# A change to a kernel

A Trainium2 kernel in raw Bass. Each change is traced through the code before it is run; then its result is given, and at the end why.

## The inputs

From the reference program:

~~~python
D_MODEL = 1024
BATCH = 1
SEQ = 512
DEPTH = 2
GRID_W = 64
CTX_LEN = 256
N_HEADS = 8
QK_NOPE = 64
QK_ROPE = 32
V_HEAD = 64
Q_LORA = 384
KV_LORA = 256
W_ATTN_IN = Q_LORA + KV_LORA + QK_ROPE
ATTN_SCALE = 1.0 / math.sqrt(QK_NOPE + QK_ROPE)
Q_BLOCK = 128
ROPE_THETA = 10000.0
FOURIER_GROUPS = 6
FOURIER_GROUP_W = 64
W_FOURIER = FOURIER_GROUPS * FOURIER_GROUP_W
SSM_GROUP_W = 16
SSM_GROUPS = 24
SSM_STATE = 64
W_SSM = SSM_GROUPS * SSM_GROUP_W
W_IN = W_ATTN_IN + W_FOURIER + W_SSM
N_BRANCH = 3
D_FF = 4 * D_MODEL
EPS = 1e-6
kernel_name = "hybrid_mla_fnet_s5_prefix_block"
~~~

The reference program's inputs, by name, type and shape:

~~~text
x: float32 [1, 512, 1024]
c: float32 [1, 1024]
ctx: float32 [1, 256, 1024]
c_ctx: float32 [1024]
ada_w: float32 [2, 1024, 6144]
ada_b: float32 [2, 6144]
ln1: float32 [2, 1024]
ln2: float32 [2, 1024]
w_in: float32 [2, 1024, 1440]
q_norm: float32 [2, 384]
w_uq: float32 [2, 384, 768]
kv_norm: float32 [2, 256]
w_ukv: float32 [2, 256, 1024]
ssm_a_re: float32 [2, 2, 24, 64]
ssm_a_im: float32 [2, 2, 24, 64]
ssm_log_step: float32 [2, 2, 24]
ssm_b_re: float32 [2, 2, 24, 64, 16]
ssm_b_im: float32 [2, 2, 24, 64, 16]
ssm_c_re: float32 [2, 2, 24, 16, 64]
ssm_c_im: float32 [2, 2, 24, 16, 64]
ssm_d: float32 [2, 384]
w_glu: float32 [2, 384, 384]
b_glu: float32 [2, 384]
w_br_attn: float32 [2, 512, 1024]
w_br_fourier: float32 [2, 384, 1024]
w_br_ssm: float32 [2, 384, 1024]
w_gate: float32 [2, 1024, 3072]
b_gate: float32 [2, 3072]
w_out: float32 [2, 1024, 1024]
w_mlp1: float32 [2, 1024, 4096]
w_mlp2: float32 [2, 4096, 1024]
final_norm: float32 [1024]
~~~

## The kernel

This version passes the check below. Parts that the changes do not touch are left out, as marked.

~~~python
from contextlib import ExitStack
import numpy as np
import concourse.bass as bass
from concourse import mybir
F32 = mybir.dt.float32
F32R = mybir.dt.float32r
ALU = mybir.AluOpType
ACT = mybir.ActivationFunctionType
AXX = mybir.AxisListType.X
P = 128
D = 1024
KD = D // P
LAT, CTX = 512, 256
TOK = LAT + CTX
DEPTH = 2
HEADS = 8
NOPE, ROPE, VH = 64, 32, 64
QL, KVL = 384, 256
KQ, KKV = QL // P, KVL // P
SCALE = 1.0 / float(np.sqrt(NOPE + ROPE))
GROUPS, GP, NS = 24, 16, 64
# ... lines 22 to 27 stand in the diff
RAW_SLOTS, W_SLOTS = 2, 4
ADA_TILES = 48
ADA_PAIRS = ADA_TILES // 8
ADA_AT = ((0, 3, 4, 6), (6, 8, 9, 10))
class Signal:
    def __init__(self, sem, book):
        self.sem, self.book, self.new = sem, book, {}
        self.n, self.body, self.turns = 0, None, 1
    def mark(self, key, by=1):
        self.n += by
        self.new[key] = (self.n, self.body)
        return by
    def at(self, key, turn=0):
        n, body = self.book.get(key, (1, None))
        if body is not None:
            n = turn * self.book["loop", body] + n
        return n
    def start_loop(self, name):
        self.body, self.first = name, self.n
    def end_loop(self, turns):
        k = self.n - self.first
        self.new["loop", self.body] = k
        self.n += (turns - 1) * k
        self.body = None
def build(nc, A, out, book):
    ctx = ExitStack()
    with ctx:
        BASE = 16512
        CONST, RING = BASE, BASE + 8192
        HREG = RING + (RAW_SLOTS + 2 * W_SLOTS) * KD * P * 4
        REST = HREG + 2 * KD * TOK * 4
        def at(name, off, shape, dt=F32):
            return nc.alloc_sbuf_tensor_at(name, shape, dt, offset=off)
# ... lines 61 to 70 left out
        ones = const("ones", [P, P])
# ... lines 72 to 83 left out
        eps_col = const("eps_col", [P, 1])
        a8r = const("a8r", [P, DEPTH, 2, GROUPS])
        a8i = const("a8i", [P, DEPTH, 2, GROUPS])
        sc_t1 = const("sc_t1", [P, 2, GROUPS])
        sc_t2 = const("sc_t2", [P, 2, GROUPS])
# ... lines 89 to 95 left out
        hh = at("hh", HREG, [P, KD, TOK], F32R)
        hl = at("hl", HREG + KD * TOK * 4, [P, KD, TOK], F32R)
        def rest(name, off, shape, dt=F32):
            return at(name, REST + off, shape, dt)
        zq = rest("zq", 0, [P, KQ, TOK])
        zkv = rest("zkv", 9216, [P, KKV, TOK])
        kk = rest("kk", 15360, [P, 2, TOK])
        zf = rest("zf", 21504, [P, 3, TOK])
        of = rest("of", 21504, [P, 3, TOK])
        zs = rest("zs", 30720, [P, 3, CH, NC])
        us = rest("us", 39936, [P, GROUPS, NC])
        osm = rest("osm", 39936, [P, 3, TOK])
        snat = rest("snat", 49152, [P, 2, GROUPS, NC])
        yp = rest("yp", 49152, [P, 3, TOK])
        yg = rest("yg", 58368, [P, 3, TOK])
        ss = rest("ss", 67584, [P, NC + 1, 2, GROUPS])
        bint = rest("bint", 89088, [P, GROUPS, 2, P])
        cout = rest("cout", 89088, [P, 2, GROUPS, P])
        toep = rest("toep", 67584, [P, GROUPS, P])
# ... lines 115 to 130 stand in the diff
        gt = rest("gt", 24576, [P, 2, TOK])
        acc = rest("acc", 30720, [P, TOK])
        tmp = rest("tmp", 33792, [P, TOK])
# ... lines 134 to 137 left out
        x = rest("x", 49152, [P, KD, TOK])
        nt = rest("nt", 0, [P, 2, TOK])
        sqt = rest("sqt", 6144, [P, 2, TOK])
# ... lines 141 to 146 stand in the diff
        ms = rest("ms", 79872, [P, 2, TOK])
        xo = rest("xo", 73728, [P, KD, LAT])
        t1 = rest("t1", 0, [P, 3072])
        t2 = rest("t2", 12288, [P, 3072])
        bin_ = rest("bin", 24576, [P, 2, GROUPS, CH, GP])
        binT = rest("binT", 49152, [P, GROUPS, 2, P])
        cz = rest("cz", 73728, [P, 2, 12, 15, GP])
        b_in = rest("b_in", 96768, [P, 2, GROUPS, GP])
        c_in = rest("c_in", 99840, [P, 2, GROUPS, GP])
        bb = rest("bb", 102912, [P, 2, GROUPS, GP])
        pw8 = rest("pw8", 105984, [P, CH + 1, 2, GROUPS])
        p_in = rest("p_in", 107712, [P, CH, 2, GROUPS])
# ... lines 159 to 165 stand in the diff
        def dram(name, shape):
            return nc.dram_tensor(name, shape, F32, kind="Internal").ap()
        bin_d = dram("bin_d", (DEPTH, P, GROUPS * 2 * P))
        cout_d = dram("cout_d", (DEPTH, P, GROUPS * 2 * P))
        toep_d = dram("toep_d", (DEPTH, P, GROUPS, P))
        zs_d = dram("zs_d", (DEPTH, 3, P, TOK))
        y_d = dram("y_d", (DEPTH, GROUPS, GP, CH, NC))
        x_d = dram("x_d", (P, KD, TOK))
        signals = []
        def signal(name):
            signals.append(Signal(ctx.enter_context(nc.semaphore(name)), book.setdefault(name, {})))
            signals[-1].name = name
# ... lines 178 to 184 stand in the diff
        silu_ready = signal("silu_ready")
        w_turn = signal("w_turn")
# ... lines 187 to 193 stand in the diff
        prep_act = signal("prep_act")
        prep_dve = signal("prep_dve")
        prep_pe = signal("prep_pe")
# ... lines 197 to 203 left out
        rstd_ready = signal("rstd_ready")
# ... lines 205 to 207 left out
        in_act = signal("in_act")
        in_dve = signal("in_dve")
        ropes = signal("ropes")
        sn_sq = signal("sn_sq")
        sn_used = signal("sn_used")
        sn_root = signal("sn_root")
        sn_scale = signal("sn_scale")
        dft_in = signal("dft_in")
        fr_a = signal("fr_a")
        fr_pq = signal("fr_pq")
        fr_b = signal("fr_b")
        fr_evac = signal("fr_evac")
        zs_stored = signal("zs_stored")
        us_in = signal("us_in")
        bint_in = signal("bint_in")
        cout_in = signal("cout_in")
# ... lines 224 to 226 left out
        bu_act = signal("bu_act")
        bu_dve = signal("bu_dve")
        scan = signal("scan")
        snat_act = signal("snat_act")
        snat_dve = signal("snat_dve")
        y_done = signal("y_done")
        y_evac = signal("y_evac")
# ... lines 234 to 239 left out
        os_ready = signal("os_ready")
# ... lines 241 to 273 left out
        def pair(p, n):
            return ps[:, p % 4, 0:n]
        def spans(n):
            return [(0, 512)] + ([(512, 768)] if n > 512 else [])
        def product(pe, p, w, kts, xh, xl, n, first, last):
            ins = None
            for i, (kw, kx) in enumerate(kts):
                for j, (ww, xx) in enumerate(((whi, xh), (whi, xl), (wlo, xh))):
                    for a, b in spans(n):
                        ins = pe.matmul(ps[:, p % 4, a:b], ww[:, w % W_SLOTS, kw * P:(kw + 1) * P],
                                        xx[:, kx, a:b], start=(first and i == 0 and j == 0),
                                        stop=(last and i == len(kts) - 1 and j == 2))
            return ins
        def wait_w(pe, t):
            pe.wait_ge(w_split.sem, 2 * (t + 1))
        def pe_rms(pe, key, n):
            for k in range(KD):
                pe.wait_ge(sq_ready.sem, sq_ready.at((key, k)))
                for a, b in spans(n):
                    ins = pe.matmul(ps[:, 3, a:b], ones[:, :], sqt[:, k % 2, a:b], start=(k == 0), stop=(k == KD - 1))
                ins.then_inc(sq_used.sem, sq_used.mark((key, k)))
        def pe_ada(pe, first, turns):
            o = ps[:, 3, 0:DEPTH * ADA_TILES * 2].rearrange("p (a b c) -> p a b c", b=8, c=2)
# ... lines 297 to 308 stand in the diff
                        ins = pe.matmul(o[:, i, 4 * j + q, :], ada_rows[:, j, q * P:(q + 1) * P], ident[0:2, 0:2],
                                        start=True, stop=True, skip_group_check=True)
                    ins.then_inc(ada_turned.sem, 1)
# ... lines 312 to 318 stand in the diff
        def pe_layer(pe, l):
            n = TOK if l == 0 else LAT
# ... lines 321 to 392 stand in the diff
                if o == 2:
                    pe.wait_ge(glu_sig.sem, glu_sig.at((l, 0)))
                for k in range(3):
                    for a, b in spans(TOK):
                        ins = pe.matmul(ps[:, o % 2, a:b], wglu[:, k, o * P:o * P + P], yg[:, k, a:b],
                                        start=(k == 0), stop=(k == 2))
# ... lines 399 to 405 stand in the diff
                    pe.wait_ge(ol_ready.sem, ol_ready.at((l, h2 - 1)))
                for j in range(2):
                    for k in range(KQ):
                        for a, b in spans(n):
                            ins = pe.matmul(ps[:, j, a:b], pw[:, (j * KQ + k) * P:(j * KQ + k + 1) * P], zq[:, k, a:b],
                                            start=(k == 0), stop=(k == KQ - 1))
# ... lines 412 to 417 left out
                for b in range(TOK // P):
                    for k in range(KKV):
                        ins = pe.matmul(ps[:, 3, b * P:b * P + P], zkv[:, k, b * P:b * P + P],
                                        pw[:, (8 + k) * P:(9 + k) * P], start=(k == 0), stop=(k == KKV - 1),
                                        skip_group_check=True)
                ins.then_inc(v_done.sem, v_done.mark((l, h2)))
                pe.wait_ge(ropes.sem, ropes.at(("q", l, h2, 1, 2)))
# ... lines 425 to 457 left out
            for m in range(KD):
                t = t0 + N_IN + 5 * m
                seq = 6 * m
                full = [(k, k) for k in range(KD)]
# ... lines 462 to 505 left out
            with pe.Fori(0, QUARTERS) as i:
# ... lines 507 to 514 left out
                for m in range(KD):
# ... lines 516 to 520 left out
                    product(pe, m, KD + m, [(k, k) for k in range(KD)], midh, midl, n, True, True).then_inc(
                        w_used.sem, w_used.mark((l, "m2", m)))
# ... lines 523 to 526 left out
        def _(pe):
# ... lines 528 to 557 left out
            for l in range(DEPTH):
                pe_layer(pe, l)
            pe_rms(pe, (DEPTH, 1), LAT)
        w_main = A["w_main"]
# ... lines 562 to 574 stand in the diff
            with sp.Fori(1, n_all // RAW_SLOTS) as i:
                for u in range(RAW_SLOTS):
                    sp.wait_ge(w_split.sem, i * 4 + (2 * u - 2))
                    sp.dma_start(raw[:, u, :], w2[i, u]).then_inc(raw_full[u].sem, 16)
        @block.gpsimd
        def _(pool):
            def split(t0, u, i):
                pool.wait_ge(raw_full[u % 2].sem, i * 32 + 16 * (u // 2 + 1))
                if t0:
                    pool.wait_ge(w_used.sem, i * 4 + (u - 3))
                pool.sem_inc(w_turn.sem, 1)
                pool.tensor_scalar(whi[:, u, :], raw[:, u % 2, :], 1.0, 0.0, ALU.mult, ALU.add).then_inc(w_split.sem, 1)
# ... lines 587 to 592 stand in the diff
                for u in range(W_SLOTS):
                    split(True, u, i)
        def act_rms(act, key, n):
            for k in range(KD):
                if k >= 2:
                    act.wait_ge(sq_used.sem, sq_used.at((key, k - 2)))
                act.activation(sqt[:, k % 2, 0:n], x[:, k, 0:n], ACT.Square).then_inc(
                    sq_ready.sem, sq_ready.mark((key, k)))
            act.wait_ge(sq_used.sem, sq_used.at((key, KD - 1)))
            act.activation(rstd[:, 0:n], ps[:, 3, 0:n], ACT.Sqrt, bias=eps_col[:, 0:1],
                                              scale=1.0 / D).then_inc(rms_ready.sem, rms_ready.mark(key))
        def act_norm(act, l, w, n):
            act_rms(act, (l, w), n)
            row = 0 if w == 1 else 3
            for k in range(KD):
                act.wait_ge(nt_ready.sem, nt_ready.at((l, w, k)))
                for s, (a, b) in enumerate(spans(n)):
                    ins = act.activation(hh[:, k, a:b], nt[:, k % 2, a:b], ACT.Identity,
                                         bias=ada[:, l, row * KD + k, s:s + 1])
                ins.then_inc(hi_ready.sem, hi_ready.mark((l, w, k)))
        def act_layer(act, l):
            n = TOK if l == 0 else LAT
            act_norm(act, l, 1, TOK)
            act.wait_ge(lo_ready.sem, lo_ready.at((l, 1, KD - 1)))
# ... lines 617 to 674 stand in the diff
            act.copy(o[:, NCL:NC], v[:, 0:NCC]).then_inc(snat_act.sem, snat_act.mark(l))
            act.wait_ge(snat_act.sem, snat_act.at(l))
            act.wait_ge(snat_dve.sem, snat_dve.at(l))
            act.dma_start(toep[:], toep_d[l]).then_inc(toep_in.sem, toep_in.mark(l, 16))
            act.dma_start(wglu[:].rearrange("p k m -> p (k m)"), A["w_glu"][l]).then_inc(
                glu_w_in.sem, glu_w_in.mark(l, 16))
            act.wait_ge(y_evac.sem, y_evac.at((l, 5)))
            for s in range(CH):
                act.dma_start(y_d[l].rearrange("g p s c -> s p g c")[s],
                                                us[s * GP:(s + 1) * GP, :, :]).then_inc(
# ... lines 685 to 690 left out
            for o in range(3):
                act.wait_ge(glu_done.sem, glu_done.at((l, o)))
                if o:
                    act.wait_ge(os_ready.sem, os_ready.at((l, o - 1)))
                act.activation(sig[:, :], ps[:, o % 2, 0:TOK], ACT.Sigmoid,
                                                bias=b_glu[:, l, o:o + 1]).then_inc(glu_sig.sem, glu_sig.mark((l, o)))
            act.wait_ge(os_ready.sem, os_ready.at((l, 2)))
            nq = n // P
            for h2 in range(4):
                if h2:
                    act.wait_ge(v_done.sem, v_done.at((l, h2 - 1)))
                act.dma_start(pw[:, :], A["w_pair"][l, h2]).then_inc(pw_in.sem, pw_in.mark((l, h2), 16))
                for j in range(2):
                    act.wait_ge(q_done.sem, q_done.at((l, h2, j)))
                    act.copy(qq[0:64, j, 0:n], ps[0:64, j, 0:n]).then_inc(q_act.sem, q_act.mark((l, h2, j)))
                act.wait_ge(k_done.sem, k_done.at((l, h2)))
                act.copy(kk[0:64, 0, :], ps[0:64, 2, 0:TOK])
                act.copy(kk[0:64, 1, :], ps[64:128, 2, 0:TOK]).then_inc(k_act.sem, k_act.mark((l, h2)))
                act.wait_ge(v_done.sem, v_done.at((l, h2)))
                act.copy(vv[:].rearrange("p b v -> p (b v)"), ps[:, 3, 0:TOK]).then_inc(v_act.sem, v_act.mark((l, h2)))
                units = [(j, b) for j in range(2) for b in range(nq)]
                def exponent(u):
# ... lines 713 to 716 left out
                    act.activation(pr[:, u % 3, a:TOK], ps[:, u % 2, a:TOK], ACT.Exp,
                                                      bias=nmx[:, u % 4:u % 4 + 1], scale=SCALE,
# ... lines 719 to 770 left out
        def _(act):
# ... lines 772 to 815 left out
                act.wait_ge(prep_dve.sem, prep_dve.at((l, "cout")))
                act.dma_start(cout_d[l], bin_[:].rearrange("p r g s q -> p (r g s q)")).then_inc(
                    prep_stored.sem, prep_stored.mark((l, "cout"), 16))
# ... lines 819 to 843 left out
            act.wait_ge(prep_stored.sem, prep_stored.at((1, "cout")))
            act.wait_ge(prep_v_stored.sem, prep_v_stored.at(1))
            act.wait_ge(prep_dve.sem, prep_dve.at((1, "cz1")))
            act.wait_ge(x_in.sem, x_in.at("first"))
# ... lines 848 to 854 left out
        def dve_norm(dve, l, w, n):
            dve.wait_ge(rms_ready.sem, rms_ready.at((l, w)))
            dve.reciprocal(rstd[:, 0:n], rstd[:, 0:n]).then_inc(rstd_ready.sem, rstd_ready.mark((l, w)))
            dve.wait_ge(rstd_ready.sem, rstd_ready.at((l, w)))
# ... lines 859 to 875 left out
        def rotate(dve, src, dst, part, n, key):
            dve.tensor_tensor(part[64:96, 0:n], src[64:96, 0:n], rope[64:96, 0:n], ALU.mult).then_inc(
                ropes.sem, ropes.mark((*key, 0)))
            dve.tensor_tensor(dst[0][64:96, 0:n], src[96:128, 0:n], rope[96:128, 0:n], ALU.mult).then_inc(
                ropes.sem, ropes.mark((*key, 1)))
            dve.wait_ge(ropes.sem, ropes.at((*key, 1)))
            dve.tensor_tensor(dst[0][64:96, 0:n], dst[0][64:96, 0:n], part[64:96, 0:n], ALU.add).then_inc(
                ropes.sem, ropes.mark((*key, 2)))
            if len(dst) > 1:
                dve.wait_ge(ropes.sem, ropes.at((*key, 2)))
                dve.tensor_copy(dst[1][64:96, 0:n], dst[0][64:96, 0:n]).then_inc(ropes.sem, ropes.mark((*key, 3)))
# ... lines 887 to 911 stand in the diff
            dve.wait_ge(bu_act.sem, bu_act.at((l, 5)))
# ... lines 913 to 943 stand in the diff
                                               yp[:, i, :], ALU.mult, ALU.add)
            ins.then_inc(y_skip.sem, y_skip.mark(l))
            for o in range(3):
                dve.wait_ge(glu_sig.sem, glu_sig.at((l, o)))
                dve.tensor_tensor(osm[:, o, :].rearrange("p (c s) -> p s c", s=CH),
                                                    yg[:, o, :].rearrange("p (s c) -> p s c", s=CH),
# ... lines 950 to 955 stand in the diff
                    if j or h2:
                        dve.wait_ge(ropes.sem, ropes.at(("q", l, h2 - (1 - j), 1 - j, 2)))
                    rotate(dve, ps[:, j, :], (qq[:, j],), rt, n, ("q", l, h2, j))
# ... lines 959 to 970 left out
                for u, (j, b) in enumerate(units):
# ... lines 972 to 975 left out
                    dve.reciprocal(rsm[:, c:c + 1], sm[:, c:c + 1]).then_inc(
# ... lines 977 to 984 left out
            for dst, src, hi in ((osl, osm, osh), (ofl, of, ofh)):
                dve.wait_ge(mh_ready.sem, mh_ready.at((l, dst is ofl)))
# ... lines 987 to 989 left out
            for m in range(KD):
                for j in range(3):
# ... lines 992 to 994 left out
                    else:
                        dve.wait_ge(w_used.sem, w_used.at(l * N_TILES + N_IN + 5 * m + 3))
# ... lines 997 to 999 left out
                        dve.wait_ge(m_ready.sem, m_ready.at((l, m, "part")))
# ... lines 1001 to 1006 left out
                            m_ready.sem, m_ready.mark((l, m, "part")))
# ... lines 1008 to 1120 left out
                dve.wait_ge(prep_stored.sem, prep_stored.at((0, "cout")))
# ... lines 1122 to 1149 left out
        def _(dve):
# ... lines 1151 to 1163 left out
            for l in range(DEPTH):
                for w in range(2):
                    r0 = (1, 4)[w] * KD
# ... lines 1167 to 1172 left out
            dve.wait_ge(rms_ready.sem, rms_ready.at((DEPTH, 1)))
            dve.reciprocal(rstd[:, 0:LAT], rstd[:, 0:LAT]).then_inc(rstd_ready.sem, rstd_ready.mark("fin"))
            dve.wait_ge(rstd_ready.sem, rstd_ready.at("fin"))
            for k in range(KD):
                dve.scalar_tensor_tensor(xo[:, k, :], x[:, k, 0:LAT], fnorm[:, k:k + 1],
                                                            rstd[:, 0:LAT], ALU.mult, ALU.mult).then_inc(
# ... lines 1179 to 1181 left out
def lay_out(inp):
# ... lines 1183 to 1203 left out
    for l in range(L):
        w = a["w_in"][l]
        r0 = QL + KVL
# ... lines 1207 to 1213 stand in the diff
        for m in range(KD):
            one = np.concatenate([ba[m], bs[m][:, :P], bs[m][:, :3 * P]], 1)
            two = np.concatenate([bs[m][:, P:], bf[m], bf[m]], 1)
# ... lines 1217 to 1248 left out
    tab = np.zeros((P, TOK), np.float32)
# ... lines 1250 to 1277 left out
~~~

## The check

Each version is built for the chip and then run in the instruction-level simulator with its race detector on. The run must end, and the outputs must be finite and agree with the reference within bounds. A version can fail by a data race, a semaphore race, a deadlock, NaN or inf, wrong values, a read of memory that it has not written, or a refusal by the build. The simulator fills memory that was never written with NaN and refuses most reads of bytes that still belong to an earlier tile. The race detector takes semaphore waits and drains, with what follows from them, as order. Queue order serves between TensorE's matmuls and transposes, except in the row-tile case below; on another engine it does not order a compute instruction's write after an earlier compute instruction's read, whatever the distance. It also counts as data races, when nothing orders them, two engines on one PSUM bank and 32-partition quadrant, reads included; two matmuls from different row tiles of one tiling mode into one bank and quadrant; and two Pool instructions in which different Q7 cores both read or both write the same 16 partitions, the cores being counted from each operand's start partition. A wait on an engine's compute instruction covers its earlier compute instructions. Most reads of SBUF or PSUM bytes last written under another tensor's name are refused, padding included.

## Change 1, to the kernel above

~~~diff
--- before.py
+++ after.py
@@ -22,6 +22,7 @@
 CH = 8
 NC = TOK // CH
 NCL, NCC = LAT // CH, CTX // CH
+SCAN_SPLIT = 5
 EPS = 1e-6
 N_IN, N_MERGE, N_OUT, QUARTERS = 12, 40, 8, 4
 N_TILES = N_IN + N_MERGE + N_OUT + QUARTERS * 16
@@ -115,16 +116,15 @@
         wglu = rest("wglu", 79872, [P, 3, 3 * P])
         sig = rest("sig", 84480, [P, TOK])
         pq = rest("pq", 49152, [P, TOK // P, 3, 2 * P])
-        dft_l = rest("dft_l", 67584, [P, LAT // P, 2, LAT])
-        dft_c = rest("dft_c", 83968, [P, CTX // P, 2, CTX])
-        c64 = rest("c64", 88064, [P, 2 * P])
+        dft_l = rest("dft_l", 89088, [P, LAT // P, 2, LAT])
+        dft_c = rest("dft_c", 105472, [P, CTX // P, 2, CTX])
+        c64 = rest("c64", 109568, [P, 2 * P])
         qq = rest("qq", 49152, [P, 2, TOK])
         vv = rest("vv", 55296, [P, TOK // P, P])
         pr = rest("pr", 58368, [P, 3, TOK])
         pt = rest("pt", 67584, [P, TOK // P, LAT])
         pw = rest("pw", 79872, [P, 1280])
         rt = rest("rt", 84992, [P, TOK])
-        rt_k = rest("rt_k", 39936, [P, TOK])
         oah = rest("oah", 89088, [P, 4, TOK], F32R)
         oal = rest("oal", 89088 + 12288, [P, 4, TOK], F32R)
         m_sb = rest("m_sb", 0, [P, KD, TOK])
@@ -141,6 +141,7 @@
         rstd = rest("rstd", 12288, [P, TOK])
         sq_s = rest("sq_s", 49152, [P, 2, TOK])
         rs_s = rest("rs_s", 55296, [P, TOK])
+        rs_q = rest("rs_q", 110592, [P, TOK])
         midh = rest("midh", 0, [P, KD, TOK], F32R)
         midl = rest("midl", 24576, [P, KD, TOK], F32R)
         mr = rest("mr", 73728, [P, 2, TOK])
@@ -159,7 +160,7 @@
         p_out = rest("p_out", 109248, [P, CH, 2, GROUPS])
         p_z = rest("p_z", 110784, [P, 15, 2, GROUPS])
         vsb = at("vsb", HREG, [GP, GROUPS, 15 * GP])
-        ada_w = at("ada_w", HREG + 23040, [P, 4, D])
+        ada_w = at("ada_w", RING + RAW_SLOTS * 4096, [P, 8, D])
         abuf = at("abuf", HREG + 39424, [P, 24, GROUPS])
         ada_rows = at("ada_rows", HREG + 41728, [2, 2, 512])
         ps = ctx.enter_context(nc.psum_tensor("ps", [P, 4, 1024], F32))
@@ -178,7 +179,7 @@
             return signals[-1]
         consts_in = signal("consts_in")
         cvec_in = signal("cvec_in")
-        ada_used = [signal(f"ada_used{u}") for u in range(4)]
+        ada_used = [signal(f"ada_used{u}") for u in range(8)]
         ada_row = [signal(f"ada_row{j}") for j in range(2)]
         ada_turned = signal("ada_turned")
         ada_ready = signal("ada_ready")
@@ -187,7 +188,7 @@
         w_split = signal("w_split")
         w_used = signal("w_used")
         ones_ready = signal("ones_ready")
-        ada_full = [signal(f"ada_full{u}") for u in range(4)]
+        ada_full = [signal(f"ada_full{u}") for u in range(8)]
         raw_full = [signal(f"raw_full{u}") for u in range(RAW_SLOTS)]
         prep_loaded = signal("prep_loaded")
         prep_c_loaded = signal("prep_c_loaded")
@@ -297,12 +298,12 @@
             with pe.Fori(first, first + turns) as i:
                 for j in range(2):
                     for u in range(4):
-                        pe.wait_ge(ada_full[u].sem, i * 32 + 16 * (j + 1))
+                        pe.wait_ge(ada_full[4 * j + u].sem, i * 16 + 16)
                         for k in range(2):
                             ins = pe.matmul(ps[0:2, 2, 512 * j:512 * j + 512], svec[:, 2 * u + k, :],
-                                            ada_w[:, u, 512 * k:512 * k + 512], start=(u == 0 and k == 0),
+                                            ada_w[:, 4 * j + u, 512 * k:512 * k + 512], start=(u == 0 and k == 0),
                                             stop=(u == 3 and k == 1))
-                        ins.then_inc(ada_used[u].sem, 1)
+                        ins.then_inc(ada_used[4 * j + u].sem, 1)
                 for j in range(2):
                     pe.wait_ge(ada_row[j].sem, i + 1)
                     for q in range(4):
@@ -312,7 +313,7 @@
         def act_ada(act, first, turns):
             with act.Fori(first, first + turns) as i:
                 for j in range(2):
-                    act.wait_ge(ada_used[3].sem, i * 2 + (j + 1))
+                    act.wait_ge(ada_used[4 * j + 3].sem, i + 1)
                     if first:
                         act.wait_ge(ada_turned.sem, i * 2 + (j - 1))
                     act.copy(ada_rows[:, j, :], ps[0:2, 2, 512 * j:512 * j + 512]).then_inc(ada_row[j].sem, 1)
@@ -321,72 +322,87 @@
             t0 = l * N_TILES
             pe_rms(pe, (l, 1), TOK)
             pe.wait_ge(lo_ready.sem, lo_ready.at((l, 1, KD - 1)))
-            for i in range(N_IN):
-                w = t0 + i
-                wait_w(pe, w)
-                if i >= 4:
-                    if i == 6:
-                        pe.wait_ge(ropes.sem, ropes.at(("k", l, 3)))
-                    elif i - 4 in (3, 4, 5):
-                        pe.wait_ge(in_dve.sem, in_dve.at((l, i - 4)))
-                    else:
-                        pe.wait_ge(in_act.sem, in_act.at((l, i - 4)))
-                ins = product(pe, i, w, [(k, k) for k in range(KD)], hh, hl, TOK if i < 6 else n, True, True)
-                ins.then_inc(w_used.sem, w_used.mark(w))
-            pe.wait_ge(in_act.sem, in_act.at((l, N_IN - 1)))
-            pe.wait_ge(in_dve.sem, in_dve.at((l, 5)))
-            for q, (kts, m) in enumerate(((KQ, n), (KKV, TOK))):
+            full = [(k, k) for k in range(KD)]
+            def tile(i, p):
+                wait_w(pe, t0 + i)
+                product(pe, p, t0 + i, full, hh, hl, TOK if i < 6 else n, True, True).then_inc(
+                    w_used.sem, w_used.mark(t0 + i))
+            def square_sums(q, kts, m):
                 for k in range(kts):
                     pe.wait_ge(sn_sq.sem, sn_sq.at((l, q, k)))
                     for a, b in spans(m):
-                        ins = pe.matmul(ps[:, q, a:b], ones[:, :], sq_s[:, k % 2, a:b],
+                        ins = pe.matmul(ps[:, 2, a:b], ones[:, :], sq_s[:, k % 2, a:b],
                                         start=(k == 0), stop=(k == kts - 1))
                     ins.then_inc(sn_used.sem, sn_used.mark((l, q, k)))
-            pe.wait_ge(dft_in.sem, dft_in.at(l))
-            blocks = range(n // P)
-            for b in blocks:
-                if b >= 2:
-                    pe.wait_ge(fr_pq.sem, fr_pq.at((l, b - 2)))
-                for i in range(3):
-                    ins = pe.matmul(ps[:, 2 + b % 2, i * 256:i * 256 + 256], zf[:, i, b * P:b * P + P],
-                                    c64[:, :], start=True, stop=True)
-                ins.then_inc(fr_a.sem, fr_a.mark((l, b)))
-            pe.wait_ge(fr_pq.sem, fr_pq.at((l, len(blocks) - 1)))
-            pe.wait_ge(sn_root.sem, sn_root.at((l, 1)))
-            for i in range(3):
-                for (a, e), tab, b0, nb in ((spans(n)[0], dft_l, 0, 4),) + (((512, 768), dft_c, 4, 2),) * (n > 512):
-                    for b in range(nb):
-                        for cs in range(2):
-                            ins = pe.matmul(ps[:, i, a:e], pq[:, b0 + b, i, cs * P:cs * P + P], tab[:, b, cs, :],
-                                            start=(b == 0 and cs == 0), stop=(b == nb - 1 and cs == 1))
-                ins.then_inc(fr_b.sem, fr_b.mark((l, i)))
+            for i in range(4):
+                tile(i, i)
+            pe.wait_ge(in_dve.sem, in_dve.at((l, 0)))
+            tile(4, 0)
+            pe.wait_ge(in_dve.sem, in_dve.at((l, 1)))
+            tile(5, 1)
+            pe.wait_ge(in_dve.sem, in_dve.at((l, 2)))
+            square_sums(1, KKV, TOK)
             pe.wait_ge(us_in.sem, us_in.at((l, CH - 1)))
             pe.wait_ge(bint_in.sem, bint_in.at(l))
-            pe.wait_ge(fr_evac.sem, fr_evac.at((l, 2)))
+            pe.wait_ge(in_act.sem, in_act.at((l, 3)))
             for q in range(6):
+                if q == 1:
+                    pe.wait_ge(sn_root.sem, sn_root.at((l, 1)))
                 if q >= 2:
                     pe.wait_ge(bu_act.sem, bu_act.at((l, q - 2)))
                     pe.wait_ge(bu_dve.sem, bu_dve.at((l, q - 2)))
                 for ri in range(2):
                     for j in range(4):
                         g = 4 * q + j
-                        ins = pe.matmul(ps[:, q % 2, ri * 512 + j * NC:ri * 512 + (j + 1) * NC], bint[:, g, ri, :],
+                        ins = pe.matmul(ps[:, 3 - q % 2, ri * 512 + j * NC:ri * 512 + (j + 1) * NC], bint[:, g, ri, :],
                                         us[:, g, :], start=True, stop=True)
                 ins.then_inc(bu_done.sem, bu_done.mark((l, q)))
+            pe.wait_ge(bu_act.sem, bu_act.at((l, 5)))
+            pe.wait_ge(bu_dve.sem, bu_dve.at((l, 5)))
+            tile(6, 2)
+            tile(7, 3)
+            pe.wait_ge(in_act.sem, in_act.at((l, 4)))
+            tile(8, 0)
+            pe.wait_ge(ropes.sem, ropes.at(("k", l, 3)))
+            tile(9, 1)
+            pe.wait_ge(in_act.sem, in_act.at((l, 6)))
+            square_sums(0, KQ, n)
+            pe.wait_ge(in_act.sem, in_act.at((l, 7)))
+            tile(10, 3)
+            pe.wait_ge(in_act.sem, in_act.at((l, 8)))
+            tile(11, 0)
+            pe.wait_ge(dft_in.sem, dft_in.at(l))
+            pe.wait_ge(in_act.sem, in_act.at((l, N_IN - 1)))
+            pe.wait_ge(sn_root.sem, sn_root.at((l, 0)))
+            blocks = range(n // P)
+            for b in blocks:
+                if b >= 2:
+                    pe.wait_ge(fr_pq.sem, fr_pq.at((l, b - 2)))
+                for i in range(3):
+                    ins = pe.matmul(ps[:, 1 + b % 2, i * 256:i * 256 + 256], zf[:, i, b * P:b * P + P],
+                                    c64[:, :], start=True, stop=True)
+                ins.then_inc(fr_a.sem, fr_a.mark((l, b)))
+            pe.wait_ge(fr_pq.sem, fr_pq.at((l, len(blocks) - 1)))
+            for i in range(3):
+                for (a, e), tab, b0, nb in ((spans(n)[0], dft_l, 0, 4),) + (((512, 768), dft_c, 4, 2),) * (n > 512):
+                    for b in range(nb):
+                        for cs in range(2):
+                            ins = pe.matmul(ps[:, (3, 0, 1)[i], a:e], pq[:, b0 + b, i, cs * P:cs * P + P],
+                                            tab[:, b, cs, :], start=(b == 0 and cs == 0), stop=(b == nb - 1 and cs == 1))
+                ins.then_inc(fr_b.sem, fr_b.mark((l, i)))
+            pe.wait_ge(fr_evac.sem, fr_evac.at((l, 2)))
             pe.wait_ge(snat_act.sem, snat_act.at(l))
             pe.wait_ge(snat_dve.sem, snat_dve.at(l))
             pe.wait_ge(cout_in.sem, cout_in.at(l))
             pe.wait_ge(toep_in.sem, toep_in.at(l))
-            for q in range(6):
-                if q >= 2:
-                    pe.wait_ge(y_evac.sem, y_evac.at((l, q - 2)))
-                for j in range(4):
-                    g = 4 * q + j
-                    o = ps[:, 2 + q % 2, j * NC:(j + 1) * NC]
-                    pe.matmul(o, cout[:, 0, g, :], snat[:, 0, g, :], start=True, stop=False)
-                    pe.matmul(o, cout[:, 1, g, :], snat[:, 1, g, :], start=False, stop=False)
-                    ins = pe.matmul(o, toep[:, g, :], us[:, g, :], start=False, stop=True)
-                ins.then_inc(y_done.sem, y_done.mark((l, q)))
+            for g in range(GROUPS):
+                q, j = divmod(g, 4)
+                o = ps[:, 1 + q // 2, 512 * (q % 2) + j * NC:512 * (q % 2) + (j + 1) * NC]
+                pe.matmul(o, cout[:, 0, g, :], snat[:, 0, g, :], start=True, stop=False)
+                pe.matmul(o, cout[:, 1, g, :], snat[:, 1, g, :], start=False, stop=False)
+                ins = pe.matmul(o, toep[:, g, :], us[:, g, :], start=False, stop=True)
+                if j == 3:
+                    ins.then_inc(y_done.sem, y_done.mark((l, q)))
             pe.wait_ge(gelu.sem, gelu.at(l))
             pe.wait_ge(glu_w_in.sem, glu_w_in.at(l))
             for o in range(3):
@@ -399,7 +415,7 @@
                 ins.then_inc(glu_done.sem, glu_done.mark((l, o)))
             pe.wait_ge(glu_sig.sem, glu_sig.at((l, 2)))
             nq = n // P
-            pe.wait_ge(sn_scale.sem, sn_scale.at(l))
+            pe.wait_ge(sn_scale.sem, sn_scale.at((l, 0)))
             for h2 in range(4):
                 pe.wait_ge(pw_in.sem, pw_in.at((l, h2)))
                 if h2:
@@ -562,13 +578,13 @@
         n_all = DEPTH * N_TILES
         @block.sync
         def _(sp):
-            ada4 = A["ada_w"].rearrange("(a b) p n -> a b p n", b=4)
-            for u in range(4):
-                sp.dma_start(ada_w[:, u, :], ada4[0, u]).then_inc(ada_full[u].sem, ada_full[u].mark(u, 16))
-            with sp.Fori(1, DEPTH * ADA_TILES // 4) as i:
-                for u in range(4):
+            ada8 = A["ada_w"].rearrange("(a b) p n -> a b p n", b=8)
+            for u in range(8):
+                sp.dma_start(ada_w[:, u, :], ada8[0, u]).then_inc(ada_full[u].sem, 16)
+            with sp.Fori(1, DEPTH * ADA_PAIRS) as i:
+                for u in range(8):
                     sp.wait_ge(ada_used[u].sem, i)
-                    sp.dma_start(ada_w[:, u, :], ada4[i, u]).then_inc(ada_full[u].sem, 16)
+                    sp.dma_start(ada_w[:, u, :], ada8[i, u]).then_inc(ada_full[u].sem, 16)
             w2 = w_main.rearrange("(a b) p n -> a b p n", b=RAW_SLOTS)
             for u in range(RAW_SLOTS):
                 sp.dma_start(raw[:, u, :], w2[0, u]).then_inc(raw_full[u].sem, 16)
@@ -587,6 +603,7 @@
                 pool.wait_ge(w_split.sem, i * 8 + (2 * u + 1))
                 pool.tensor_tensor(wlo[:, u, :], raw[:, u % 2, :], whi[:, u, :].bitcast(F32), ALU.subtract).then_inc(
                     w_split.sem, 1)
+            pool.wait_ge(ada_turned.sem, DEPTH * ADA_PAIRS * 2)
             for u in range(W_SLOTS):
                 split(False, u, 0)
             with pool.Fori(1, n_all // W_SLOTS) as i:
@@ -617,58 +634,63 @@
             if l == 1:
                 act.dma_start(x_d, x[:, :, :]).then_inc(x_spilled.sem, x_spilled.mark(l, 16))
                 act.wait_ge(x_spilled.sem, x_spilled.at(l))
-            for dst, src in ((dft_l, "dft_l"), (dft_c, "dft_c"), (c64, "c64")):
-                act.dma_start(dst[:], A[src]).then_inc(dft_in.sem, dft_in.mark(l, 16))
-            act.dma_start(bint[:].rearrange("p g r s -> p (g r s)"), bin_d[l]).then_inc(
-                bint_in.sem, bint_in.mark(l, 16))
-            for i in (0, 1, 6, 7, 8, 9, 10, 11):
+            act.dma_start(bint[:].rearrange("p g r s -> p (g r s)"), bin_d[l]).then_inc(bint_in.sem, bint_in.mark(l, 16))
+            def evacuate(i, dst, p):
                 act.wait_ge(w_used.sem, w_used.at(l * N_TILES + i))
-                dst = {0: zkv[:, 0], 1: zkv[:, 1], 6: zq[:, 0], 7: zq[:, 1], 8: zq[:, 2],
-                       9: zf[:, 0], 10: zf[:, 1], 11: zf[:, 2]}[i]
                 m = TOK if i < 6 else n
-                act.copy(dst[:, 0:m], pair(i, m)).then_inc(in_act.sem, in_act.mark((l, i)))
-                if i == 6:
-                    act.wait_ge(in_dve.sem, in_dve.at((l, 5)))
-                    act.dma_start(zs_d[l].rearrange("i p f -> p i f"),
-                                                     zs[:].rearrange("p i s c -> p i (s c)")).then_inc(
-                                                         zs_stored.sem, zs_stored.mark(l, 16))
-                if i == 8:
-                    act.wait_ge(zs_stored.sem, zs_stored.at(l))
-                    v = zs_d[l].rearrange("i (g p) (s c) -> s p (i g) c", p=GP, s=CH)
-                    for s in range(CH):
-                        act.dma_start(us[s * GP:(s + 1) * GP, :, :], v[s]).then_inc(us_in.sem, us_in.mark((l, s), 16))
-            for q, (src, kts, m) in enumerate(((zq, KQ, n), (zkv, KKV, TOK))):
-                for k in range(kts):
-                    if k >= 2:
-                        act.wait_ge(sn_used.sem, sn_used.at((l, q, k - 2)))
-                    elif q:
-                        act.wait_ge(sn_used.sem, sn_used.at((l, 0, KQ - 1)))
-                    act.activation(sq_s[:, k % 2, 0:m], src[:, k, 0:m], ACT.Square).then_inc(
-                        sn_sq.sem, sn_sq.mark((l, q, k)))
-                act.wait_ge(sn_used.sem, sn_used.at((l, q, kts - 1)))
-                if q:
-                    act.wait_ge(sn_scale.sem, sn_scale.at((l, 0)))
-                act.activation(rs_s[:, 0:m], ps[:, q, 0:m], ACT.Sqrt, bias=eps_col[:, 0:1],
-                                                scale=1.0 / (kts * P)).then_inc(sn_root.sem, sn_root.mark((l, q)))
-            act.wait_ge(sn_scale.sem, sn_scale.at(l))
-            for b in range(n // P):
-                act.wait_ge(fr_a.sem, fr_a.at((l, b)))
-                act.copy(pq[:, b, :, :].rearrange("p i c -> p (i c)"), ps[:, 2 + b % 2, 0:768]).then_inc(
-                    fr_pq.sem, fr_pq.mark((l, b)))
-            for i in range(3):
-                act.wait_ge(fr_b.sem, fr_b.at((l, i)))
-                act.copy(of[:, i, 0:n], ps[:, i, 0:n]).then_inc(fr_evac.sem, fr_evac.mark((l, i)))
+                act.copy(dst[:, 0:m], pair(p, m)).then_inc(in_act.sem, in_act.mark((l, i)))
+            def square(q, src, k, m):
+                if k >= 2:
+                    act.wait_ge(sn_used.sem, sn_used.at((l, q, k - 2)))
+                act.activation(sq_s[:, k % 2, 0:m], src[:, k, 0:m], ACT.Square).then_inc(sn_sq.sem, sn_sq.mark((l, q, k)))
+            act.wait_ge(in_dve.sem, in_dve.at((l, 2)))
+            act.dma_start(zs_d[l].rearrange("i p f -> p i f"), zs[:].rearrange("p i s c -> p i (s c)")).then_inc(
+                zs_stored.sem, zs_stored.mark(l, 16))
+            evacuate(3, zkv[:, 0], 3)
+            act.wait_ge(zs_stored.sem, zs_stored.at(l))
+            v = zs_d[l].rearrange("i (g p) (s c) -> s p (i g) c", p=GP, s=CH)
+            for s in range(CH):
+                act.dma_start(us[s * GP:(s + 1) * GP, :, :], v[s]).then_inc(us_in.sem, us_in.mark((l, s), 16))
+            evacuate(4, zkv[:, 1], 0)
+            act.wait_ge(in_act.sem, in_act.at((l, 4)))
+            for k in range(KKV):
+                square(1, zkv, k, TOK)
+            act.wait_ge(sn_used.sem, sn_used.at((l, 1, KKV - 1)))
+            act.activation(rs_s[:, :], ps[:, 2, 0:TOK], ACT.Sqrt, bias=eps_col[:, 0:1], scale=1.0 / (KKV * P)).then_inc(
+                sn_root.sem, sn_root.mark((l, 1)))
             for q in range(6):
                 act.wait_ge(bu_done.sem, bu_done.at((l, q)))
                 for ri in range(2):
-                    v = ps[0:64, q % 2, ri * 512:ri * 512 + 4 * NC].rearrange("p (g c) -> p g c", c=NC)
+                    v = ps[0:64, 3 - q % 2, ri * 512:ri * 512 + 4 * NC].rearrange("p (g c) -> p g c", c=NC)
                     o = ss[0:64, :, ri, 4 * q:4 * q + 4].rearrange("p j g -> p g j")
                     act.copy(o[:, :, 1 + NCC:1 + NC], v[:, :, 0:NCL])
                     ins = act.copy(o[:, :, 1:1 + NCC], v[:, :, NCL:NC])
                 ins.then_inc(bu_act.sem, bu_act.mark((l, q)))
-            act.dma_start(cout[:].rearrange("p r g s -> p (r g s)"), cout_d[l]).then_inc(
-                cout_in.sem, cout_in.mark(l, 16))
-            act.wait_ge(scan.sem, scan.at((l, 7, 3), NC // 8 - 1))
+            for dst, src in ((dft_l, "dft_l"), (dft_c, "dft_c"), (c64, "c64")):
+                act.dma_start(dst[:], A[src]).then_inc(dft_in.sem, dft_in.mark(l, 16))
+            for k in range(2):
+                evacuate(6 + k, zq[:, k], 2 + k)
+                act.wait_ge(in_act.sem, in_act.at((l, 6 + k)))
+                square(0, zq, k, n)
+            evacuate(8, zq[:, 2], 0)
+            evacuate(9, zf[:, 0], 1)
+            act.wait_ge(in_act.sem, in_act.at((l, 8)))
+            square(0, zq, 2, n)
+            act.wait_ge(sn_used.sem, sn_used.at((l, 0, KQ - 1)))
+            act.activation(rs_q[:, 0:n], ps[:, 2, 0:n], ACT.Sqrt, bias=eps_col[:, 0:1], scale=1.0 / (KQ * P)).then_inc(
+                sn_root.sem, sn_root.mark((l, 0)))
+            evacuate(10, zf[:, 1], 3)
+            evacuate(11, zf[:, 2], 0)
+            for b in range(n // P):
+                act.wait_ge(fr_a.sem, fr_a.at((l, b)))
+                act.copy(pq[:, b, :, :].rearrange("p i c -> p (i c)"), ps[:, 1 + b % 2, 0:768]).then_inc(
+                    fr_pq.sem, fr_pq.mark((l, b)))
+            for i in range(3):
+                act.wait_ge(fr_b.sem, fr_b.at((l, i)))
+                act.copy(of[:, i, 0:n], ps[:, (3, 0, 1)[i], 0:n]).then_inc(fr_evac.sem, fr_evac.mark((l, i)))
+            act.wait_ge(sn_scale.sem, sn_scale.at((l, 0)))
+            act.dma_start(cout[:].rearrange("p r g s -> p (r g s)"), cout_d[l]).then_inc(cout_in.sem, cout_in.mark(l, 16))
+            act.wait_ge(scan.sem, scan.at((l, 1, 7, 3), NC // 8 - SCAN_SPLIT - 1))
             o = snat[0:64].rearrange("p r g c -> p c (r g)")
             v = ss[0:64].rearrange("p j r g -> p j (r g)")
             act.copy(o[:, 0:NCL], v[:, NCC:NC])
@@ -887,25 +909,26 @@
         def dve_layer(dve, l):
             n = TOK if l == 0 else LAT
             dve_norm(dve, l, 1, TOK)
-            dve.wait_ge(w_used.sem, w_used.at(l * N_TILES + 2))
-            rotate(dve, ps[:, 2, :], (kk[:, 0], kk[:, 1]), rt_k, TOK, ("k", l))
-            for i in (3, 4, 5):
+            for i in range(3):
                 dve.wait_ge(w_used.sem, w_used.at(l * N_TILES + i))
-                dve.tensor_copy(zs[:, i - 3, :, :], pair(i, TOK).rearrange("p (c s) -> p s c", s=CH)).then_inc(
+                dve.tensor_copy(zs[:, i, :, :], pair(i, TOK).rearrange("p (c s) -> p s c", s=CH)).then_inc(
                     in_dve.sem, in_dve.mark((l, i)))
-            for q, (src, kts, m) in enumerate(((zq, KQ, n), (zkv, KKV, TOK))):
+            dve.wait_ge(w_used.sem, w_used.at(l * N_TILES + 5))
+            rotate(dve, ps[:, 1, :], (kk[:, 0], kk[:, 1]), kk[:, 1], TOK, ("k", l))
+            def scale(q, src, rs, kts, m):
                 dve.wait_ge(sn_root.sem, sn_root.at((l, q)))
-                dve.reciprocal(rs_s[:, 0:m], rs_s[:, 0:m]).then_inc(rstd_ready.sem, rstd_ready.mark((l, "s", q)))
+                dve.reciprocal(rs[:, 0:m], rs[:, 0:m]).then_inc(rstd_ready.sem, rstd_ready.mark((l, "s", q)))
                 dve.wait_ge(rstd_ready.sem, rstd_ready.at((l, "s", q)))
                 for k in range(kts):
                     ins = dve.scalar_tensor_tensor(src[:, k, 0:m], src[:, k, 0:m], qkn[:, l, q * KQ + k:q * KQ + k + 1],
-                                                   rs_s[:, 0:m], ALU.mult, ALU.mult)
-                ins.then_inc(sn_scale.sem, sn_scale.mark((l, 0) if q == 0 else l))
-            dve.wait_ge(fr_evac.sem, fr_evac.at((l, 2)))
+                                                   rs[:, 0:m], ALU.mult, ALU.mult)
+                ins.then_inc(sn_scale.sem, sn_scale.mark((l, q)))
+            scale(1, zkv, rs_s, KKV, TOK)
+            dve.memset(ss[:, 0, :, :], 0.0).then_inc(scan.sem, scan.mark((l, "zero")))
             for q in range(6):
                 dve.wait_ge(bu_done.sem, bu_done.at((l, q)))
                 for ri in range(2):
-                    v = ps[64:128, q % 2, ri * 512:ri * 512 + 4 * NC].rearrange("p (g c) -> p g c", c=NC)
+                    v = ps[64:128, 3 - q % 2, ri * 512:ri * 512 + 4 * NC].rearrange("p (g c) -> p g c", c=NC)
                     o = ss[64:128, NC:0:-1, ri, 4 * q:4 * q + 4].rearrange("p j g -> p g j")
                     ins = dve.tensor_copy(o, v)
                 ins.then_inc(bu_dve.sem, bu_dve.mark((l, q)))
@@ -913,31 +936,35 @@
             dve.wait_ge(bu_dve.sem, bu_dve.at((l, 5)))
             prev = ss[:, 0:NC, :, :].rearrange("p (a b) r g -> p a b r g", b=8)
             cur = ss[:, 1:NC + 1, :, :].rearrange("p (a b) r g -> p a b r g", b=8)
-            dve.memset(ss[:, 0, :, :], 0.0).then_inc(scan.sem, scan.mark((l, "zero")))
             go = scan.n
-            scan.start_loop((l, "scan"))
-            with dve.Fori(0, NC // 8) as i:
-                for u in range(8):
-                    dve.wait_ge(scan.sem, i * 32 + (4 * u + go))
-                    dve.tensor_tensor(sc_t1[:], a8r[:, l], prev[:, i, u], ALU.mult).then_inc(
-                        scan.sem, scan.mark((l, u, 0)))
-                    dve.tensor_tensor(sc_t2[:, ::-1, :], a8i[:, l], prev[:, i, u], ALU.mult).then_inc(
-                        scan.sem, scan.mark((l, u, 1)))
-                    dve.wait_ge(scan.sem, scan.at((l, u, 0), i))
-                    dve.tensor_tensor(cur[:, i, u], cur[:, i, u], sc_t1[:], ALU.add).then_inc(
-                        scan.sem, scan.mark((l, u, 2)))
-                    dve.wait_ge(scan.sem, scan.at((l, u, 2), i))
-                    dve.tensor_tensor(cur[:, i, u], cur[:, i, u], sc_t2[:], ALU.add).then_inc(
-                        scan.sem, scan.mark((l, u, 3)))
-            scan.end_loop(NC // 8)
-            dve.wait_ge(scan.sem, scan.at((l, 7, 3), NC // 8 - 1))
+            def steps(part, first, last):
+                scan.start_loop((l, part))
+                with dve.Fori(first, last) as i:
+                    for u in range(8):
+                        dve.wait_ge(scan.sem, i * 32 + (4 * u + go))
+                        dve.tensor_tensor(sc_t1[:], a8r[:, l], prev[:, i, u], ALU.mult).then_inc(
+                            scan.sem, scan.mark((l, part, u, 0)))
+                        dve.tensor_tensor(sc_t2[:, ::-1, :], a8i[:, l], prev[:, i, u], ALU.mult).then_inc(
+                            scan.sem, scan.mark((l, part, u, 1)))
+                        dve.wait_ge(scan.sem, i * 32 + (4 * u + go + 1))
+                        dve.tensor_tensor(cur[:, i, u], cur[:, i, u], sc_t1[:], ALU.add).then_inc(
+                            scan.sem, scan.mark((l, part, u, 2)))
+                        dve.wait_ge(scan.sem, i * 32 + (4 * u + go + 3))
+                        dve.tensor_tensor(cur[:, i, u], cur[:, i, u], sc_t2[:], ALU.add).then_inc(
+                            scan.sem, scan.mark((l, part, u, 3)))
+                scan.end_loop(last - first)
+            steps(0, 0, SCAN_SPLIT)
+            scale(0, zq, rs_q, KQ, n)
+            steps(1, SCAN_SPLIT, NC // 8)
+            dve.wait_ge(scan.sem, scan.at((l, 1, 7, 3), NC // 8 - SCAN_SPLIT - 1))
+            dve.wait_ge(fr_b.sem, fr_b.at((l, 2)))
             o = snat[64:128].rearrange("p r g c -> p c (r g)")
             v = ss[64:128, NC - 1::-1].rearrange("p j r g -> p j (r g)")
             dve.tensor_copy(o, v).then_inc(snat_dve.sem, snat_dve.mark(l))
             for q in range(6):
                 dve.wait_ge(y_done.sem, y_done.at((l, q)))
                 dve.tensor_copy(us[:, 4 * q:4 * q + 4, :].rearrange("p g c -> p (g c)"),
-                                                ps[:, 2 + q % 2, 0:4 * NC]).then_inc(y_evac.sem, y_evac.mark((l, q)))
+                                                ps[:, 1 + q // 2, 512 * (q % 2):512 * (q % 2) + 4 * NC]).then_inc(y_evac.sem, y_evac.mark((l, q)))
             dve.wait_ge(y_in.sem, y_in.at(l))
             for i in range(3):
                 ins = dve.scalar_tensor_tensor(yp[:, i, :], zs[:, i].rearrange("p s c -> p (s c)"), ssm_d[:, l, i:i + 1],
@@ -950,6 +977,7 @@
                                                     sig[:, :].rearrange("p (s c) -> p s c", s=CH), ALU.mult).then_inc(
                                                         os_ready.sem, os_ready.mark((l, o)))
             nq = n // P
+            dve.wait_ge(os_ready.sem, os_ready.at((l, 2)))
             for h2 in range(4):
                 for j in range(2):
                     dve.wait_ge(q_done.sem, q_done.at((l, h2, j)))
@@ -1207,7 +1235,7 @@
         kr = w[:, r0:r0 + ROPE]
         kr = np.concatenate([kr, kr[:, swap]], 1)
         f0, s0 = r0 + ROPE, r0 + ROPE + 384
-        w = np.concatenate([w[:, QL:r0], kr, kr, w[:, s0:], w[:, :QL], w[:, f0:s0]], 1)
+        w = np.concatenate([w[:, s0:], w[:, QL:r0], kr, kr, w[:, :QL], w[:, f0:s0]], 1)
         main.append(tiles(w))
         g = tiles(a["w_gate"][l])
         ba, bf, bs = (tiles(a[n][l]) for n in ("w_br_attn", "w_br_fourier", "w_br_ssm"))
~~~

### Trace

1. Hunks in order.
- `SCAN_SPLIT = 5` is new; `NC // 8` is 12.
- `dft_l`, `dft_c`, `c64` move to 89088, 105472, 109568. `rt_k` goes; `rs_q` is new at 110592.
- `ada_w` becomes 8 slots at `RING + RAW_SLOTS * 4096`; `ada_used` and `ada_full` become 8 semaphores each. PE, ACT and sync follow, and Pool gains a wait on `ada_turned`.
- `pe_layer`: the order becomes SSM tiles, KV, rope, the `bint` products, Q, Fourier, then the y products. PSUM pairs change.
- `act_layer` and `dve_layer` follow; the scan is cut in two; the zero memset moves ahead of the `bu` copies; a wait on `os_ready` is added.
- `lay_out` permutes the columns of `w_in`.

2. `ada_w`. A ring slot is KD*P*4 = 4096 B: raw takes 8192 B, and the eight split slots take the next 32768 B. `ada_w` is 8*4096 = 32768 B, so it covers exactly the split slots if raw comes first in the ring (those lines are left out). Can Pool write `whi` too early? It waits `ada_turned >= DEPTH * ADA_PAIRS * 2` = 24. Each turn gives two increments, over 12 turns 24. The PE increment follows all matmuls of that turn, each behind `ada_full`, so both DMA writes and PE reads are ordered. Could PE need split weights before turn 12? The old `ada_w` lay inside `hh` (HREG+23040), which layer 0 overwrites, so the turns already had to precede the layers. Sync issues its ada loads before raw and waits only on `ada_used`. No cycle shows.

3. Ada counts. Turn 0 waits 16 on each slot; turn 5 waits 96, turn 11 waits 192. Sync at i refills slot u after `ada_used[u] >= i`, i.e. after turn i-1. ACT waits `ada_used[4 * j + 3]` at i+1. The DRAM view has 96/8 = 12 rows. Consistent.

4. Column order: `w[:, s0:]` is 384 columns (tiles 0-2), KV 256 (3, 4), `kr, kr` 128 (5), Q 384 (6-8), Fourier 384 (9-11). The destinations match: `zs` 0-2, `zkv` 3-4, rotate on pair 1 for tile 5, `zq`, `zf`. Tiles stay in order for `w_used`, so Pool's counts hold.

5. PSUM through the input phase.
- Tiles 0-3 take pairs 0-3; pair 3's RMS sum was read before `lo_ready`.
- Tile 4 in pair 0 is behind `in_dve` 0, tile 5 in pair 1 behind `in_dve` 1, `square_sums(1)` in pair 2 behind `in_dve` 2.
- `bu` q=0 uses pair 3 behind `in_act` 3; q=1 pair 2 behind `sn_root` (l,1); q=2..5 behind both evacuations of q-2. ACT reads partitions 0-63 and DVE 64-127, different quadrants.
- Tiles 6, 7 (pairs 2, 3) follow `bu` 5; tile 8 follows `in_act` 4; tile 9 follows ropes k 3.
- `square_sums(0)` in pair 2 follows `in_act` 6; tile 10 in pair 3 follows 7; tile 11 in pair 0 follows 8.

6. Fourier and y. `fr_a` alternates pairs 1 and 2: pair 1 is free by `in_act` 11 (covers 9), pair 2 by `sn_root` (l,0). `fr_b` uses pairs 3, 0, 1, free by `in_act` 10, 11 and the last `fr_pq`. The y products give each q one bank in pairs 1-3, after `fr_evac` 2 and the `fr_pq` waits. DVE reads bank q while PE writes a later bank; this replaces the removed `y_evac` waits. GLU goes behind `gelu`.

7. SBUF at 89088-113664. `bint` fills 24576 B. `dft_l` 16384 + `dft_c` 4096 + `c64` 1024 + `rs_q` 3072 = 24576, ending at the same 113664. Are these written while PE still reads `bint`? ACT issues the dft loads after its wait on `bu_done` (l,5), and writes `rs_q` later. `cout` is loaded after the `fr_b` waits and `sn_scale` (l,0), which closes the reads of the tables and of `rs_q`.

8. SBUF at 49152. `pq` block 2 covers `rs_s` (55296). DVE's reads in `scale(1)` precede its `bu_dve`; PE waits that before tile 6, and ACT waits PE. `snat` overlaps `pq`: DVE now waits `fr_b` (l,2), and ACT has waited it too. `ss` (67584-86208) no longer meets the dft tables, so the dropped `fr_evac` wait is not missed. Does the early memset hit a live `x`? It follows `sn_root` (l,1), which ACT gives after `nt_ready` and, in layer 1, after `x_spilled`.

9. `sq_s`: ACT waits `sn_used` (1,1) before reusing it for q=0, and slot 0 for k=2 waits `sn_used` (0,0). Squares wait on their own evacuation. The moved `us` loads follow `zs_stored`; `rt_k`, which shared that space, is gone.

10. Rotate with `part` = `kk[:, 1]`. The product goes to `kk[64:96, 1]`, the add reads it after a wait on mark 1 (covering 0), then the copy overwrites it after mark 2. The two SBUF inputs of the add both start at 64, one quadrant, as the Trainium skill asks of VectorE.

11. Scan counts. With go after the zero mark, turn i, step u waits go+32i+4u, then +1 and +3. Part 0 ends at go+160; part 1 starts at i=5 with the same number. The middle turn i=6 starts at go+192. The final `scan.at((l, 1, 7, 3), 6)` is go+192+6*32 = go+384, exactly the last increment.

12. Deadlock between the three queues. DVE sits in `scale(0)` until `sn_root` (l,0), which needs PE tiles 6-9, `square_sums(0)` and ACT; none waits for steps of part 1. ACT's `cout` load waits `scale(0)`, and PE waits `cout` only after `fr_evac`. PE's `us_in` needs `in_dve` 2 alone. Each chain advances. `sn_root`, `sn_used` and `sn_scale` keys are marked in the order q=1, q=0 on every queue, as waited.

13. The new `os_ready` wait is on DVE's own earlier work, so it cannot block; it protects `sig` under `rt` (84992).

14. Weighing. No fault appears in the printed lines. The riskiest access is Pool's writes over `ada_w`, closed by `pool.wait_ge(ada_turned.sem, DEPTH * ADA_PAIRS * 2)`, and next the dft loads over `bint`, closed by ACT's `bu_done` waits. Left-out users of the ring remain a small doubt. The forecast is that the version passes.

Verdict before the run: it passes the check (chance of passing: 84 in 100).

### Result

The version passed the check.

## Why change 1 passed

A near version failed with a data race:

~~~text
RaceCondition: Single-core race (core 0)
READ(zq_77) without proper synchronization with prior op WRITE(zq_77) which is Activation instruction #190, but this READ is only synchronized with Activation instructions through #188.
Prior Instruction I-8791 : ACT TensorCopy wait:S[w_used]>=9 out=[dt.float32@zq_77_set+1536:[[2304, 128], [1, 768]]] in=[dt.float32@ps_set:[[4096, 128], [1, 768]]]  update:S[in_act]++1
Current Instruction I-8795 : ACT Activation wait:S[sn_used]>=3 out=[dt.float32@sq_s_118_set:[[1536, 128], [1, 768]]] in=[dt.float32@zq_77_set+1536:[[2304, 128], [1, 768]], 0, 1, 0] func=ActivationFunctionType.Square  update:S[sn_sq]++1
~~~

From that version to this one:

~~~diff
--- before.py
+++ after.py
@@ -395,15 +395,13 @@
             pe.wait_ge(snat_dve.sem, snat_dve.at(l))
             pe.wait_ge(cout_in.sem, cout_in.at(l))
-            def y_bank(g):
-                q, j = divmod(g, 4)
-                return ps[:, 1 + q // 2, 512 * (q % 2) + j * NC:512 * (q % 2) + (j + 1) * NC]
-            for g in range(GROUPS):
-                pe.matmul(y_bank(g), cout[:, 0, g, :], snat[:, 0, g, :], start=True, stop=False, skip_group_check=True)
-                pe.matmul(y_bank(g), cout[:, 1, g, :], snat[:, 1, g, :], start=False, stop=False, skip_group_check=True)
             pe.wait_ge(toep_in.sem, toep_in.at(l))
             for g in range(GROUPS):
-                ins = pe.matmul(y_bank(g), toep[:, g, :], us[:, g, :], start=False, stop=True, skip_group_check=True)
-                if g % 4 == 3:
-                    ins.then_inc(y_done.sem, y_done.mark((l, g // 4)))
+                q, j = divmod(g, 4)
+                o = ps[:, 1 + q // 2, 512 * (q % 2) + j * NC:512 * (q % 2) + (j + 1) * NC]
+                pe.matmul(o, cout[:, 0, g, :], snat[:, 0, g, :], start=True, stop=False)
+                pe.matmul(o, cout[:, 1, g, :], snat[:, 1, g, :], start=False, stop=False)
+                ins = pe.matmul(o, toep[:, g, :], us[:, g, :], start=False, stop=True)
+                if j == 3:
+                    ins.then_inc(y_done.sem, y_done.mark((l, q)))
             pe.wait_ge(gelu.sem, gelu.at(l))
             pe.wait_ge(glu_w_in.sem, glu_w_in.at(l))
@@ -677,4 +675,5 @@
             evacuate(8, zq[:, 2], 0)
             evacuate(9, zf[:, 0], 1)
+            act.wait_ge(in_act.sem, in_act.at((l, 8)))
             square(0, zq, 2, n)
             act.wait_ge(sn_used.sem, sn_used.at((l, 0, KQ - 1)))
@@ -979,4 +978,5 @@
                                                         os_ready.sem, os_ready.mark((l, o)))
             nq = n // P
+            dve.wait_ge(os_ready.sem, os_ready.at((l, 2)))
             for h2 in range(4):
                 for j in range(2):
~~~

The place where the near version was caught is the ACT engine reading its own evacuations. `evacuate(8, zq[:, 2], 0)` writes `zq[:, 2]`, then `square(0, zq, 2, n)` reads it on the same queue. The line that orders them is `act.wait_ge(in_act.sem, in_act.at((l, 8)))`.

The near version lacks that line. Its message names both sides: a TensorCopy with `wait:S[w_used]>=9` writes `zq_77` at +1536 (2 × 768, so k = 2), which is tile 8. An Activation Square reads the same bytes after only `S[sn_used]>=3`.

That count is the three sums (1,0), (1,1), (0,0). The PE's (0,0) sum rests on `zq[:, 0]`, so it says nothing of ACT's copy of tile 8. The reader is synchronised through #188, while the write is #190; #188 is likely the copy of tile 7, which ACT itself waits for.

The deciding rule comes from the check's text and the message: queue order on ACT does not order this read after the write; a semaphore wait does. The other squares have their waits: in_act 4 before the KV pair, and `in_act.at((l, 6 + k))` for k = 0 and 1.

The near version also lacked the `os_ready` wait before `rotate` writes `rt` over `sig`. The kernel before change 1 lacked it too and passed: ACT waits `os_ready.at((l, 2))` before it loads `pw`, PE waits `pw_in`, and DVE waits `q_done`, so the order was already there.

The diff mends a further fault that the message does not report. The near version ran the `cout` matmuls of all groups before any `toep` matmul, so four groups stood open in one bank, each with `start=True`. By the Trainium skill's page on PSUM, a later `start=True` clears the written-bits of the whole bank, so the `toep` matmuls of the first three groups would overwrite their sums instead of adding. This version finishes each group before it starts the next. The run stopped at the race, so that fault was not shown.

On a chip. No chip run of this version is shown, and a pass in the simulator leaves that open.

The trace in hindsight. The forecast was right. Step 9 decided it: "Squares wait on their own evacuation" is true for all five squares, though it quotes no wait, and step 14 ranks other accesses as riskiest. The near run shows that this edge was a real one.

Step 2 makes a false statement: "The old `ada_w` lay inside `hh` (HREG+23040)". It held 4 × 4096 = 16384 B, from 23040 to 39424, while `hh` ends at 24576. So 1536 B lay in `hh` and 14848 B in `hl`. The conclusion is unaffected.

Two more statements say too much. Step 12's "PE's `us_in` needs `in_dve` 2 alone" leaves out that ACT also waits `w_used` of tile 3 and `zs_stored` before the `us` loads; PE has issued tile 3 by then, so no cycle follows. Step 13's "it protects `sig` under `rt`" gives the new wait a task that the chain through `pw_in` and `q_done` already did.

Step 2's raw-first ring order and step 5's RMS claim rested on left-out lines; the pass is consistent with both. It settles the race and deadlock doubts for the simulator.

To carry over. When a reordering puts an ACT read right behind ACT's own evacuation of the same bytes, check that a wait covers that evacuation (its own mark or a later ACT compute instruction's serves) or that an explicit drain stands between; a wait on another engine's count for an earlier slice does not cover it.
